# A change to a kernel

A Trainium2 kernel in raw Bass. Each change is traced through the code before it is run; then its result is given, and at the end why.

## The inputs

From the reference program:

~~~python
D_MODEL = 1024
BATCH = 1
SEQ = 512
DEPTH = 1
DEC_BATCH = 8
DEC_SEQ = 4
PAST_LEN = 1024
PAGE_SIZE = 128
NSA_HEADS = 8
NSA_KV = 2
HEAD_DIM = 64
NSA_GROUP = NSA_HEADS // NSA_KV
NSA_W = NSA_HEADS * HEAD_DIM
CMP_STRIDE = 16
CMP_LEN = 2 * CMP_STRIDE
CMP_HID = 128
SEL_BLK = 64
SEL_TOPK = 16
WINDOW = 512
Q_BLOCK = 64
ROPE_THETA = 500000.0
ROPE_DIM = HEAD_DIM // 4
HG_HEADS = 4
HG_DK = 128
HG_DV = 128
HG_W = HG_HEADS * HG_DV
HG_CHUNK = 32
MIX_W = NSA_W + HG_W
MEM_LEN = 256
CA_HEADS = 4
CA_HD = D_MODEL // CA_HEADS
FFN_HID = -(-8 * D_MODEL // (3 * 256)) * 256
IN_SIZES = [NSA_W, 3 * NSA_HEADS] + [NSA_KV * HEAD_DIM] * 6 + [HG_W] * 4
N_IN = sum(IN_SIZES)
EPS = 1e-6
FORCE_SCORE = 1e4
NEG = -1e30
kernel_name = "hymba_nsa_hgrn2_decoder_step"
~~~

The reference program's inputs, by name, type and shape:

~~~text
x_prompt: float32 [1, 512, 1024]
x_sample: float32 [8, 4, 1024]
cache_cmp_k: float32 [1, 80, 128, 2, 64]
cache_cmp_v: float32 [1, 80, 128, 2, 64]
cache_sel_k: float32 [1, 80, 128, 2, 64]
cache_sel_v: float32 [1, 80, 128, 2, 64]
cache_win_k: float32 [1, 8, 512, 2, 64]
cache_win_v: float32 [1, 8, 512, 2, 64]
state_hgrn: float32 [1, 8, 4, 128, 128]
cache_mem_k: float32 [1, 8, 256, 4, 256]
cache_mem_v: float32 [1, 8, 256, 4, 256]
page_table: int32 [8, 8]
mem_prompt: float32 [1, 256, 1024]
norm_mix: float32 [1, 1024]
w_in: float32 [1, 1024, 3352]
cmp_pe_k: float32 [1, 32, 64]
cmp_w1_k: float32 [1, 2048, 128]
cmp_w2_k: float32 [1, 128, 64]
cmp_pe_v: float32 [1, 32, 64]
cmp_w1_v: float32 [1, 2048, 128]
cmp_w2_v: float32 [1, 128, 64]
nsa_out_norm: float32 [1, 512]
hg_lb_logits: float32 [2, 512]
hg_out_norm: float32 [1, 512]
w_out: float32 [1, 1024, 1024]
norm_ca: float32 [1, 1024]
norm_mem: float32 [1, 1024]
ca_wq: float32 [1, 1024, 1024]
ca_wk: float32 [1, 1024, 1024]
ca_wv: float32 [1, 1024, 1024]
ca_wo: float32 [1, 1024, 1024]
norm_ffn: float32 [1, 1024]
ffn_w_gate: float32 [1, 1024, 2816]
ffn_w_up: float32 [1, 1024, 2816]
ffn_w_down: float32 [1, 2816, 1024]
final_norm: float32 [1024]
~~~

## The kernel

This version passes the check below. Parts that the changes do not touch are left out, as marked.

~~~python
from contextlib import ExitStack
import numpy as np
import concourse.bass as bass
from concourse import mybir
F32 = mybir.dt.float32
F32R = mybir.dt.float32r
I32 = mybir.dt.int32
ALU = mybir.AluOpType
ACT = mybir.ActivationFunctionType
AX = mybir.AxisListType.X
P = 128
DM = 1024
KT = DM // P
SEQ = 512
DB, DS = 8, 4
NSMP = DB * DS
TOK = SEQ + NSMP
HALF = TOK // 2
QT = SEQ // P
# ... lines 20 to 22 left out
NH, NG, HD = 8, 2, 64
NR = NH // NG
GW = NG * HD
NSAW = NH * HD
STR = 16
SELB = 64
WIN = 512
CHID = 128
HH, HK = 4, 128
# ... lines 32 to 35 left out
EPS = 1e-6
# ... lines 37 to 46 left out
ARENA = 28100
# ... lines 48 to 50 left out
def constants():
    f = np.float32
    rows = np.arange(P)
# ... lines 54 to 100 left out
def plan():
    ring, last, chunks = [], {}, []
    splits, free, signalled = [], [], [0]
    def item(*n):
        ring.append(n)
    def chunk(*n):
        chunks.append(n)
    def used(*n):
        last[n] = len(ring) - 1
    def half(*n, key=None):
        if key is None:
            signalled[0] += 1
        splits.append(n)
        free.append(("item", key) if key else ("signal", signalled[0]))
    def by_feature(c, n):
        chunk(c, n)
        for m in range(2):
            item(c, 2 * n + m)
            half(c, n, m, key=(c, 2 * n + m))
# ... lines 120 to 192 left out
    for c in ("hf", "hq"):
        for n in range(2):
# ... lines 195 to 197 left out
            if (c, n) == ("hq", 0):
                item("nT")
    item("A", 0, 0)
    item("A", 0, 1)
# ... lines 202 to 228 stand in the diff
        by_feature("wout", n)
    for c in ("wk", "wv"):
        for n in range(4):
            chunk(c, n)
# ... lines 233 to 271 left out
    for n in range(4):
        item("ffd", 2 * n)
        item("ffd", 2 * n + 1)
        for k in range(3):
            chunk("ffd", n, k)
            for m in range(2):
                half("ffd", n, k, m, key=("ffd", 2 * n + m) if k == 2 else None)
    item("sum", 3)
    for tt in range(QT + 1):
        item("y", tt)
# ... lines 282 to 288 stand in the diff
            {n: i for i, n in enumerate(chunks)}, {n: i for i, n in enumerate(splits)}, free,
            {n: i for i, n in enumerate(raws)}, units)
# ... lines 291 to 295 left out
def build(nc, a, out, cat):
    ring, hold, chunk_last, chunks, splits, split_free, raws, units = plan()
    ctx = ExitStack()
    with ctx:
        sems = {}
        def sem(name):
            if name not in sems:
                sems[name] = ctx.enter_context(nc.semaphore(name))
            return sems[name]
        base = {}
        def sb(name, cols):
            base[name] = nc.sbuf_base
            return ctx.enter_context(nc.sbuf_tensor(name, [P, cols], F32))
        RING = [ctx.enter_context(nc.psum_tensor(f"ring{k}", [P, 1024], F32)) for k in range(3)]
        HOLD = ctx.enter_context(nc.psum_tensor("hold", [P, 1024], F32))
        psum_full = sem("psum_full")
        psum_free = [sem(f"psum_free{k}") for k in range(3)]
        hold_full, hold_free = sem("hold_full"), sem("hold_free")
        X = sb("x_res", KT * TOK)[:, :].rearrange("p (k t) -> p k t", k=KT)
        H = sb("h_norm", KT * TOK)[:, :].rearrange("p (k t) -> p k t", k=KT)
        MX = sb("mix", KT * TOK)[:, :].rearrange("p (k t) -> p k t", k=KT)
# ... lines 317 to 319 left out
        ones = sb("ones", P)
# ... lines 321 to 323 left out
        RSTD = sb("rstd", TOK)
        MEAN = sb("mean_square", TOK)
# ... lines 326 to 329 left out
        WH, WL = [ctx.enter_context(nc.sbuf_tensor(n, [P, 2048], F32R))[:, :].rearrange("p (s n) -> p s n", s=2)
                  for n in ("weight_hi", "weight_lo")]
        A = sb("arena", ARENA)
        top = {}
        def take(phase, n, first=None):
            at = top.get(phase, 0) if first is None else first
            top[phase] = at + n
            assert top[phase] <= ARENA, (phase, top[phase])
            return A[:, at:at + n]
# ... lines 339 to 341 left out
        ONT = take("nsa", 5 * NSAW)[:, 0:NR * TOK].rearrange("p (r t) -> p r t", r=NR)
# ... lines 343 to 373 left out
        cS, cPn = [[take("nsa", 64) for _ in range(2)] for _ in range(2)]
        norm_rows = nc.alloc_sbuf_tensor_at("norm_rows", [P, 1024], F32, offset=base["rstd"])[:, :]
# ... lines 376 to 388 stand in the diff
        AS_ = take("hg", HH * NSMP).rearrange("p (h t) -> p h t", h=HH)
        Sst = take("hg", HH * QT * HK).rearrange("p (h c n) -> p h c n", h=HH, c=QT)
        S0 = take("hg", HH * 1024).rearrange("p (h n) -> p h n", h=HH)
        SQN = take("hg", 2 * 1024)
# ... lines 393 to 400 left out
        mst = mst_all.rearrange("p (m n) -> p m n", m=2)
# ... lines 402 to 421 left out
        OPH, OPL = [rounded(n, base[over], KT * TOK).rearrange("p (k t) -> p k t", k=KT)
# ... lines 423 to 440 left out
        mss, msm, mrs, mtm = [small[:, at:at + 2] for at in (204, 206, 208, 210)]
        mem_junk = H.rearrange("p k t -> p (k t)")[:, 4 * TOK:4 * TOK + DM]
# ... lines 443 to 474 left out
        def raw_free(e, name):
# ... lines 476 to 482 left out
            elif rd == 0:
                full(e, ("kvc", 1, 1))
            else:
                e.wait_ge(sem("values_used"), 1)
# ... lines 487 to 492 stand in the diff
            if name[0] in BY_ROWS:
                w = w[:, :].rearrange("p (k n) -> p k n", k=KT)
                return w[:, name[-1] * KH:(name[-1] + 1) * KH], KH, 256, s, c
# ... lines 496 to 499 left out
        def half_of(T, x, kk=KT, cols=P):
            return T[:, x % 2, 0:kk * cols].rearrange("p (k n) -> p k n", k=kk)
        def split_slot_free(e, x):
# ... lines 503 to 507 left out
            else:
                e.wait_ge(sem("half_used"), what)
        class SplitsLo:
            def __init__(self, e, ops, first):
                self.e, self.ops, self.x = e, ops, first
            def upto(self, x):
                while self.x <= x:
                    w, kk, cols, _, _ = split_view(list(splits)[self.x])
                    self.e.wait_ge(sem("weights_hi"), self.x + 1)
                    self.ops.tensor_tensor(half_of(WL, self.x, kk, cols), w,
                                           half_of(WH, self.x, kk, cols).bitcast(F32), ALU.subtract).then_inc(
                                               sem("weights_lo"), 1)
# ... lines 520 to 522 left out
        def full(e, key):
            e.wait_ge(psum_full, ring[key] + 1)
        def evac(e, key):
            e.wait_ge(psum_free[ring[key] % 3], ring[key] // 3 + 1)
        def slot(key):
            return RING[ring[key] % 3]
        def freed(key):
            return psum_free[ring[key] % 3]
        block = ctx.enter_context(nc.Block())
        @block.tensor
        def _(pe):
            mm, tr = nc.tensor.matmul, nc.tensor.transpose
            def open_item(key):
                i = ring[key]
                if i >= 3:
                    pe.wait_ge(psum_free[i % 3], i // 3)
                return RING[i % 3]
            def open_hold(key):
                if hold[key]:
                    pe.wait_ge(hold_free, hold[key])
                return HOLD
# ... lines 544 to 555 left out
            passes = ((0, 0), (0, 1), (1, 0))
            def token_major(name, keys):
# ... lines 558 to 560 left out
                    pe.wait_ge(sem("weights_lo"), x + 1)
# ... lines 562 to 582 left out
                    last.then_inc(psum_full if m else sem("half_used"), 1)
            def nothing(k):
                pass
            def split_product(name, ps, rows, xh, xl, ready, first, final, cols=P):
                x = splits[name]
                pe.wait_ge(sem("weights_lo"), x + 1)
                for i, k in enumerate(rows):
                    ready(k)
                    for p, (pw, px) in enumerate(passes):
                        for hf in range(2):
                            last = mm(ps[0:cols, hf * 512:hf * 512 + HALF],
                                      half_of((WH, WL)[pw], x, KT, cols)[:, i, :],
                                      (xh, xl)[px][:, k, hf * HALF:(hf + 1) * HALF],
                                      start=(first and i == 0 and p == 0), stop=(final and i == len(rows) - 1 and p == 2))
                return last
# ... lines 598 to 624 left out
            pe.wait_ge(sem("ones"), 1)
# ... lines 626 to 849 left out
            def selected_scores(rd):
# ... lines 851 to 853 left out
                for c in range(2):
                    for b in range(4):
                        rows = slice(32 * b, 32 * b + 32)
# ... lines 857 to 932 left out
            for c in ("hf", "hq"):
                for n in range(2):
                    feature_major(c, n)
                    if (c, n) == ("hf", 0):
                        ps = open_item(("nsum",))
                        pe.wait_ge(sem("nsa_sum"), 1)
                        mm(ps[:, 0:SEQ], ones[:, :], SQN[:, 0:SEQ], start=True, stop=True).then_inc(psum_full, 1)
# ... lines 940 to 947 left out
            def level_scores(L):
                if L:
                    pe.wait_ge(sem("levels"), 2 * L - 1)
                else:
                    pe.wait_ge(sem("keys_ready"), 1)
                    for h in range(HH):
                        evac(pe, ("hq", h))
                if LEVELS[L] < DS:
                    if L == 0:
                        open_hold(("As",))
                    ns = NSMP // 2 if L else NSMP
                    for h in range(HH):
                        at = SMP_AT[L] + h * ns
                        last = mm(HOLD[0:NSMP, at:at + ns], hK[:, h, SEQ:TOK], past(hQ[:, h, SEQ:TOK], L),
                                  start=True, stop=True)
                    if L == 2:
                        last.then_inc(hold_full, 1)
                nq = P // 2 if L else P
                for part in range(1 if L else 2):
                    ps = open_item(("A", L) if L else ("A", 0, part))
                    for x in range(HH if L else 2):
                        h = x if L else 2 * part + x
                        for c in range(QT):
# ... lines 971 to 996 stand in the diff
                    evac(pe, ("klT", h))
                    for c in range(QT):
                        at = (x * QT + c) * HK
# ... lines 1000 to 1005 stand in the diff
                pe.wait_ge(sem("scores_done"), 1)
                pe.wait_ge(sem("state_steps"), 8 * (h // 2 + 1))
                pe.wait_ge(sload[h], 16)
                for c in range(QT):
                    cs = slice(c * P, (c + 1) * P)
                    if c:
                        mm(ps[:, cs], Sst[:, h, c - 1, :], hQ[:, h, cs], start=True, stop=False)
                    mm(ps[:, cs], hi[:, c, hs], AP_[:, h, cs], start=(c == 0), stop=True)
                for b in range(DB):
                    mm(ps[:, 512 + DS * b:512 + DS * b + DS], S0[:, h, b * HK:(b + 1) * HK],
                       hQ[:, h, SEQ + DS * b:SEQ + DS * b + DS], start=(b == 0), stop=False, skip_group_check=True)
# ... lines 1017 to 1028 stand in the diff
                for c in range(2):
# ... lines 1030 to 1068 stand in the diff
                if n < HH - 1:
                    sample_state(n + 1)
            pe.wait_ge(sem("mem_normed"), 1)
            for c in ("wk", "wv"):
                for n in range(4):
                    ps = open_item((c, n))
                    for hf in range(2):
                        x = splits[(c, n, hf)]
                        pe.wait_ge(sem("weights_lo"), x + 1)
# ... lines 1078 to 1085 left out
                        last.then_inc(psum_full if hf else sem("half_used"), 1)
# ... lines 1087 to 1132 left out
            def cross_score(i):
                cs = slice(i * P, (i + 1) * P)
# ... lines 1135 to 1190 left out
            for pair in ((0, 2), (4, 6), (1, 3), (5, 7)):
                for b in pair:
                    _, s, c = cross_in("v", b)
# ... lines 1194 to 1223 left out
                                          sem("half_used") if kc < 2 else psum_full, 1)
# ... lines 1225 to 1254 left out
        def halves(ps):
            return ps[:, :].rearrange("p (a t) -> p a t", a=2)[:, :, 0:HALF]
        def two(ap):
            return ap.rearrange("p (a t) -> p a t", a=2)
        def p4(ps, cols=256):
            return ps[:, 0:4 * cols].rearrange("p (t n) -> p t n", t=4)
        @block.scalar
        def _(act):
            fn = nc.scalar.activation
            step = Steps(act, "act_step")
            COPY, EXP = ACT.Copy, ACT.Exp
# ... lines 1266 to 1268 left out
            def copy_out(key, out_, in_):
                full(act, key)
                fn(out_, in_, COPY).then_inc(freed(key), 1)
            rms_count = [0]
            def rsqrt(y, m):
                rms_count[0] += 1
                act.wait_ge(sem("mean_in"), rms_count[0])
                step(fn(y, m, ACT.Ln))
                fn(y, y, EXP, scale=-0.5).then_inc(sem("rsqrt_guess"), 1)
            split_next = [0]
            def split_to(x):
                while split_next[0] <= x:
                    y = split_next[0]
                    w, kk, cols, loaded, c = split_view(list(splits)[y])
                    act.wait_ge(loaded, c)
                    split_slot_free(act, y)
                    fn(half_of(WH, y, kk, cols), w, COPY).then_inc(sem("weights_hi"), 1)
                    split_next[0] += 1
# ... lines 1287 to 1435 left out
            for n in range(len(units)):
# ... lines 1437 to 1450 left out
                for rd in range(2):
                    if n == SMS_AT + 1 + rd:
                        act.wait_ge(sem("smp_cmp_in"), rd + 1)
                        fn(cPn[rd][:, 0:NCB], cS[rd][:, 0:NCB], EXP, bias=snm1[rd][:, 0:1], scale=SCALE,
                           accum_out=sden[rd][:, 0:1]).then_inc(sem("smp_cmp_exp"), 1)
            def sample_exps(rd):
                act.wait_ge(sem("smp_sel_in"), rd + 1)
                fn(sS, sS, EXP, bias=snm1[rd][:, 1:2], scale=SCALE,
                   accum_out=sden[rd][:, 1:2]).then_inc(sem("smp_sel"), 1)
                act.wait_ge(sem("smp_win_in"), rd + 1)
                fn(wS, wS, EXP, bias=snm1[rd][:, 2:3], scale=SCALE,
                   accum_out=sden[rd][:, 2:3]).then_inc(sem("smp_win"), 1)
# ... lines 1463 to 1469 left out
            def keys_in(kind, rd, x):
                if kind == "skT" and rd:
                    act.wait_ge(psum_full, ring[("Sw", 0)] + 1)
                elif kind == "wkT":
                    act.wait_ge(hold_full, hold[("Ss", rd)] + 1)
# ... lines 1475 to 1487 left out
            act.wait_ge(hold_free, hold[("o", QT - 1)] + 1)
            fn(SQN.rearrange("p (r t) -> p r t", r=NR), ONT[:, :, 0:SEQ], ACT.Square).then_inc(sem("nsa_squares"), 1)
            split_to(splits[("hf", 1, 0)])
            act.wait_ge(sem("smp_o"), 2)
            def forget(h):
                key = ("hf", h)
                full(act, key)
                fn(two(hK[:, h, :]), halves(slot(key)), EXP, scale=-1.0).then_inc(freed(key), 1)
                split_to(splits[("hf", 0, 0)] + h + 2)
                evac(act, key)
                sigmoid(hK[:, h, :], sem("forget_sigmoid"))
# ... lines 1499 to 1506 left out
            fn(XKB[0:NSMP, 0:NSAW], osmp, ACT.Square, accum_out=ss[0:NSMP, QT:QT + 1]).then_inc(sem("smp_squares"), 1)
            rsqrt(rs5[0:NSMP, QT:QT + 1], sm5[0:NSMP, QT:QT + 1])
# ... lines 1509 to 1563 stand in the diff
                full(act, ("mT", k // 4))
                fn(MNH[:, k, :], slot(("mT", k // 4))[:, k % 4 * MEM:(k % 4 + 1) * MEM], COPY,
# ... lines 1566 to 1627 left out
            fn(yP, HOLD[:, 0:MEM], EXP, bias=msc[:, 0:1], scale=CSCALE,
               accum_out=msc[:, 1:2]).then_inc(hold_free, 1)
# ... lines 1630 to 1687 left out
        def _(dve):
            v = nc.vector
            tt_, ts, stt, cp = v.tensor_tensor, v.tensor_scalar, v.scalar_tensor_tensor, v.tensor_copy
# ... lines 1691 to 1701 left out
            def refine(y, m, t):
                rms_count[0] += 1
                dve.wait_ge(sem("rsqrt_guess"), rms_count[0])
                step(tt_(t, y, y, ALU.mult))
                step(tt_(t, t, m, ALU.mult))
                step(ts(t, t, -0.5, 1.5, ALU.mult, ALU.add))
                step(tt_(y, y, t, ALU.mult))
# ... lines 1709 to 1715 left out
                dve.sem_inc(sem("mean_in"), 1)
# ... lines 1717 to 1751 left out
            dve.sem_inc(sem("mean_in"), 1)
# ... lines 1753 to 2039 left out
            dve.sem_inc(sem("mean_in"), 1)
# ... lines 2041 to 2048 left out
            dve.sem_inc(sem("nsa_ready"), 1)
# ... lines 2050 to 2057 left out
            def total(L):
                _, _, pairs, _ = spans(L)
                return tt_(T[L][:, :, 0:pairs.shape[2]], pairs[:, :, :, 0], pairs[:, :, :, 1], ALU.mult)
            def widen(L):
                q, k, pairs, shape = spans(L)
                dve.wait_ge(sem("levels"), 2 * L - 1)
                tt_(q, q, pairs[:, :, :, 0:1].broadcast_to(shape), ALU.mult).then_inc(sem("levels"), 1)
                tt_(k, k, pairs[:, :, :, 1:2].broadcast_to(shape), ALU.mult).then_inc(sem("levels"), 1)
            step(total(1))
            m = cst("hmask")[:, 0:P]
            for part in range(2):
                key = ("A", 0, part)
                full(dve, key)
                tt_(AP_[:, 2 * part:2 * part + 2, :].rearrange("p h (c n) -> p (h c) n", c=QT),
                    slot(key)[:, :].rearrange("p (x n) -> p x n", x=2 * QT), bc(m, 1, 2 * QT),
                    ALU.mult).then_inc(freed(key), 1)
            hq_flat, hf_flat = [x.rearrange("p h t -> p (h t)") for x in (hQ, hF)]
            tt_(hq_flat, hq_flat, hf_flat, ALU.mult).then_inc(sem("levels"), 1)
            evac(dve, ("A", 0, 0))
            evac(dve, ("A", 0, 1))
            def take_scores(L):
                key, bl = ("A", L), LEVELS[L]
                m = cst("hmask")[:, P + (L - 1) * P // 2:P + L * P // 2].bitcast(I32)
                m = m.rearrange("p (k n) -> p k n", n=bl).unsqueeze(1).broadcast_to([P, HH * QT, P // (2 * bl), bl])
                acc = past(AP_.rearrange("p h t -> p (h t)"), L).rearrange("p (x k) n -> p x k n", x=HH * QT)
                data = slot(key)[:, :].rearrange("p (x k n) -> p x k n", x=HH * QT, n=bl)
                v.copy_predicated(acc, m, data).then_inc(freed(key), 1)
                evac(dve, key)
            def take_sample_scores():
                dve.wait_ge(hold_full, hold[("As",)] + 1)
# ... lines 2088 to 2090 left out
                for L in (1, 2):
# ... lines 2092 to 2098 left out
                    if L == 2:
                        ins.then_inc(hold_free, 1)
                        dve.wait_ge(hold_free, hold[("As",)] + 1)
                    else:
                        step(ins)
            def out_gate(h):
# ... lines 2105 to 2133 stand in the diff
                    dve.wait_ge(sem("state_steps"), 8 * p + 2 * c)
                    for x in range(2):
                        h, at = 2 * p + x, (x * QT + c) * HK
                        if c:
                            ins = stt(Sst[:, h, c, :], Sst[:, h, c - 1, :], T[7][:, h, c:c + 1],
                                      slot(key)[:, at:at + HK], ALU.mult, ALU.add)
                        else:
                            ins = cp(Sst[:, h, 0, :], slot(key)[:, at:at + HK])
# ... lines 2142 to 2190 stand in the diff
                    dve.wait_ge(sem("mem_hi"), k // 2 * 2 + 2)
                    key = ("mT", k // 4)
                    ins = stt(MNL[:, k, :], slot(key)[:, k % 4 * MEM:(k % 4 + 1) * MEM], GV[:, V_MEM + k:V_MEM + k + 1],
                              MNH[:, k, :].bitcast(F32), ALU.mult, ALU.subtract)
                    if k % 4 == 3:
                        ins.then_inc(freed(key), 1)
                        evac(dve, key)
                    else:
                        step(ins)
                dve.sem_inc(sem("mem_normed"), 1)
                dve.sem_inc(sem("dve_phase"), 1)
# ... lines 2202 to 2208 stand in the diff
                    if name == "ffd":
                        ts(MX[:, m, :], X[:, m, :], GV[:, V_FIN + m:V_FIN + m + 1], None, ALU.mult).then_inc(
# ... lines 2211 to 2215 left out
                    if name == "wout" and m == 6:
                        dve.wait_ge(sem("weights_lo"), WK)
# ... lines 2218 to 2223 left out
            def keys_out(x, *parts):
                for u in parts:
# ... lines 2226 to 2229 left out
                    cp(KT4[2 * (x % 2) + u], slot(key)[:, :]).then_inc(freed(key), 1)
            def cross_max(i):
# ... lines 2232 to 2237 left out
                ts(xnm[:, x], xmx[:, x], -CSCALE, None, ALU.mult).then_inc(sem("cross_max"), 1)
# ... lines 2239 to 2326 left out
            dve.sem_inc(sem("mean_in"), 1)
# ... lines 2328 to 2334 left out
        def _(pool):
            g = nc.gpsimd
            g.memset(ss, 0.0).then_inc(sem("sums_cleared"), 1)
            g.memset(ones[:, :], 1.0).then_inc(sem("ones"), 1)
# ... lines 2339 to 2401 left out
            pool.sem_inc(sem("t_stored"), 1)
# ... lines 2403 to 2414 left out
            def values_diag(h):
                if h >= 2:
                    pool.wait_ge(hold_full, hold[("dSs", h - 2)] + 1)
# ... lines 2418 to 2420 left out
            def state_scaled(h):
                full(pool, ("o", h))
                x = S0[:, h, :].rearrange("p (b e) -> p b e", b=DB)
                g.tensor_tensor(x, x, bc(T[2][:, h, SEQ // DS:TOK // DS], 2, HK), ALU.mult).then_inc(
# ... lines 2425 to 2429 left out
            for n in range(2):
                for b in range(DB):
                    rows = (WIN - DS) * GW
                    src = a["cache_win_" + "kv"[n]].rearrange("l b t g d -> (l b) (t g d)")[b, DS * GW:WIN * GW]
# ... lines 2434 to 2441 stand in the diff
            pool.wait_ge(sem("state_steps"), 16)
            g.dma_start(out["p_hgrn"][0, 0].rearrange("h d e -> d h e"), Sst[:, :, QT - 1, :]).then_inc(
# ... lines 2444 to 2453 left out
            pool.sem_inc(sem("store_phase"), 1)
            pool.wait_ge(sem("dve_phase"), 2)
            g.memset(qbc.rearrange("p k b n -> p (k b n)"), 0.0).then_inc(sem("cross_cleared"), 1)
            for c, name, src in (("wk", "p_mem_k", mst), ("wv", "p_mem_v", mv)):
                if c == "wv":
                    pool.wait_ge(sem("weights_lo"), WQ)
# ... lines 2460 to 2471 left out
            pool.sem_inc(sem("store_phase"), 1)
# ... lines 2473 to 2475 left out
        def _(sp):
# ... lines 2477 to 2497 left out
            order = list(chunks)
            def weights(name):
# ... lines 2500 to 2507 left out
                        sp.wait_ge(sem("weights_lo"), max(x for name_, x in splits.items() if name_[:-1] == before_) + 1)
                dst, loaded, _ = wsl(name)
                if name[0] == "wout":
                    dst, cs = dst.rearrange("p (k n) -> p k n", k=KT), slice(256 * name[1], 256 * name[1] + 256)
# ... lines 2512 to 2562 left out
            sp.wait_ge(hold_full, hold[("o", QT - 1)] + 1)
# ... lines 2564 to 2569 left out
            sp.wait_ge(hold_full, hold[("PV", 0)] + 1)
# ... lines 2571 to 2577 left out
                sp.dma_start(scr_o[DS * b:DS * b + DS, :].rearrange("t (h d) -> h t d", h=NH),
                             oacc[32 * (b - 4):32 * (b - 4) + 32, 512:576]).then_inc(sem("smp_o_out1"), 16)
# ... lines 2580 to 2593 stand in the diff
            for c in order[out_at + 2:out_at + 7]:
                weights(c)
# ... lines 2596 to 2647 left out
~~~

## The check

Each version is built for the chip and then run in the instruction-level simulator with its race detector on. The run must end, and the outputs must be finite and agree with the reference within bounds. A version can fail by a data race, a semaphore race, a deadlock, NaN or inf, wrong values, a read of memory that it has not written, or a refusal by the build. The simulator fills memory that was never written with NaN and refuses most reads of bytes that still belong to an earlier tile. The race detector takes semaphore waits and drains, with what follows from them, as order. Queue order serves between TensorE's matmuls and transposes, except in the row-tile case below; on another engine it does not order a compute instruction's write after an earlier compute instruction's read, whatever the distance. It also counts as data races, when nothing orders them, two engines on one PSUM bank and 32-partition quadrant, reads included; two matmuls from different row tiles of one tiling mode into one bank and quadrant; and two Pool instructions in which different Q7 cores both read or both write the same 16 partitions, the cores being counted from each operand's start partition. A wait on an engine's compute instruction covers its earlier compute instructions. Most reads of SBUF or PSUM bytes last written under another tensor's name are refused, padding included.

## Change 1, to the kernel above

~~~diff
--- before.py
+++ after.py
@@ -202,27 +202,28 @@
     for n, c in enumerate(("hi0", "hi1")):
         chunk(c)
         item(c, "p")
-        item(c, "s")
         half(c, 0)
-        half(c, 1, key=(c, "s"))
-        item("A", n + 1)
+        half(c, 1)
+        for L in range(3 * n + 1, 3 * n + 4):
+            item("A", L)
     for m in range(HH):
         if m % 2 == 0:
             chunk("hg", m // 2)
         item("hg", m)
         half("hg", m // 2, m % 2, key=("hg", m))
-        item("A", m + 3)
-    item("A", 7)
+        if m == 0:
+            item("A", 7)
+        elif m < 3:
+            item("klT", 2 * m - 2)
+            item("klT", 2 * m - 1)
+        if m > 1:
+            item("dS", m - 2)
     for h in range(HH):
-        item("klT", h)
-    item("dS", 0)
-    item("dS", 1)
-    item("o", 0)
-    for h in range(HH):
-        if h + 1 < HH:
-            item("o", h + 1)
-        item("osum", h)
-    by_feature("wout", 0)
+        item("o", h)
+    chunk("wout", 0)
+    for m in range(2):
+        item("wout", m)
+        half("wout", 0, m)
     for n in range(2):
         item("mT", n)
     for n in range(1, 4):
@@ -282,7 +283,8 @@
     hold = [("h",) + x for x in CGROUPS] + [("o", i) for i in range(QT)]
     for rd in range(2):
         hold += [("Ss", rd), ("PV", rd)]
-    hold += [("As",)] + [("dSs", h) for h in range(HH)] + [("cS",), ("cO",)]
+    hold += [("As",), ("osum",)] + [("rows", h) for h in range(HH)]
+    hold += [("dSs", h) for h in range(HH)] + [("cS",), ("cO",)]
     raws = [("c", kv, n) for kv, g4 in CGROUPS for n in group_tiles(kv, g4)]
     raws += [(k, rd, b) for rd in range(2) for k in ("sk", "sv") for b in range(4)]
     return ({n: i for i, n in enumerate(ring)}, {n: i for i, n in enumerate(hold)}, last,
@@ -376,13 +378,17 @@
         KV = [RAW[:, x, :] for x in range(RAWS)] + [XKB[:, 2048:3072], XKB[:, 3072:4096],
                                                     HXA[:, 0:1024], norm_rows]
         WKV = [x.rearrange("p r t -> p (r t)")[:, 512 * b:512 * (b + 1)] for x in (qT, qrT) for b in range(4)]
-        kltok = A[:, 0:HH * 640].rearrange("p (h c n) -> p h c n", h=HH, c=5)
         hi = take("hg", 5 * 512).rearrange("p (t n) -> p t n", t=5)
-        T = [None] + [take("hg", HH * n).rearrange("p (h n) -> p h n", h=HH)
-                      for n in (TOK // 2, TOK // 4, SEQ // 8, SEQ // 16, SEQ // 32, SEQ // 64, SEQ // 128)]
-        RS = [RSTD[:, :], take("hg", TOK)]
-        MN = [MEAN[:, :], take("hg", TOK)]
+        T = [None] * 8
+        for L, n in ((2, TOK // 4), (7, SEQ // 128)):
+            T[L] = take("hg", HH * n).rearrange("p (h n) -> p h n", h=HH)
         hsc = take("hg", TOK)
+        kl_at = top["hg"]
+        kltok = A[:, kl_at:kl_at + HH * 640].rearrange("p (h c n) -> p h c n", h=HH, c=5)
+        for L, n in ((1, TOK // 2), (3, SEQ // 8), (4, SEQ // 16), (5, SEQ // 32), (6, SEQ // 64)):
+            T[L] = take("hg", HH * n).rearrange("p (h n) -> p h n", h=HH)
+        take("hg", 2 * TOK)
+        assert top["hg"] >= kl_at + HH * 640
         hK, hQ, hF, hG = [take("hg", HH * TOK).rearrange("p (h t) -> p h t", h=HH) for _ in range(4)]
         T[0] = hF
         AP_ = take("hg", HH * SEQ).rearrange("p (h t) -> p h t", h=HH)
@@ -487,6 +493,10 @@
         def past(ap, L):
             w = 2 * LEVELS[L]
             return ap.rearrange("p (k w) -> p k w", w=w)[:, :, w // 2:w] if L else ap
+        def values_smp(n):
+            return HOLD[0:NSMP, 512 + n * 256:768 + n * 256]
+        def values_smp_full(e, n):
+            e.wait_ge(sem("half_used"), split_free[splits[(f"hi{n}", 1)]][1])
         BY_ROWS, KH = ("cmp", "sel", "win", "q0", "q1", "hi0", "hi1", "wk", "wv"), KT // 2
         def split_view(name):
             w, s, c = wsl(name[:-1])
@@ -971,26 +981,55 @@
                             cs, at = slice(c * P, (c + 1) * P), (x * QT + c) * nq
                             last = mm(ps[:, at:at + nq], hK[:, h, cs], past(hQ[:, h, cs], L), start=True, stop=True)
                     last.then_inc(psum_full, 1)
+            def values_product(n):
+                name = f"hi{n}"
+                ps = open_item((name, "p"))
+                for m in range(2):
+                    x = splits[(name, m)]
+                    pe.wait_ge(sem("weights_lo"), x + 1)
+                    w = [half_of(T_, x, KH, 256) for T_ in (WH, WL)]
+                    for tt in range(QT):
+                        for k in range(KH):
+                            for i, (pw, px) in enumerate(passes):
+                                last = mm(ps[:, tt * 256:(tt + 1) * 256],
+                                          (OPH, OPL)[px][:, m * KH + k, tt * P:(tt + 1) * P], w[pw][:, k, :],
+                                          start=(m == 0 and k == 0 and i == 0 and tt % 2 == 0),
+                                          stop=(m == 1 and k == KH - 1 and i == 2), skip_group_check=True)
+                            if m == 0 and tt == 0 and k == 0:
+                                last.then_inc(psum_full, 1)
+                            if m == 1 and tt == QT - 1 and k == KH - 1:
+                                last.then_inc(sem("values_full"), 1)
+                            yield
+                    if n == 1 and m == 0:
+                        pe.wait_ge(sem("values_in"), 1)
+                    for k in range(KH):
+                        for i, (pw, px) in enumerate(passes):
+                            last = mm(values_smp(n), (OPH, OPL)[px][:, m * KH + k, SEQ:TOK], w[pw][:, k, :],
+                                      start=(m == 0 and k == 0 and i == 0),
+                                      stop=(m == 1 and k == KH - 1 and i == 2), skip_group_check=True)
+                        if k == KH - 1:
+                            last.then_inc(sem("half_used"), 1)
+                        yield
             level_scores(0)
-            for n, c in enumerate(("hi0", "hi1")):
-                token_major(c, [(c, "p"), (c, "s")])
-                level_scores(n + 1)
-            for m in range(HH):
-                split_product(("hg", m // 2, m % 2), open_item(("hg", m)), range(KT), OPH, OPL, nothing,
-                              True, True).then_inc(psum_full, 1)
-                level_scores(m + 3)
-            level_scores(7)
-            pe.wait_ge(sem("levels"), 15)
-            for h in range(HH):
+            for n, steps in enumerate(((20, 10, 10), (13, 13, 14))):
+                product = values_product(n)
+                for j, count in enumerate(steps):
+                    for _ in range(count):
+                        next(product, None)
+                    if j == 2:
+                        next(product, None)
+                    level_scores(3 * n + j + 1)
+            def keys_to_rows(h):
+                pe.wait_ge(sem("levels"), 15)
                 ps = open_item(("klT", h))
                 for tt in range(QT + 1):
                     at, n = token_tiles(tt)
                     last = tr(ps[0:n, tt * P:(tt + 1) * P], hK[:, h, at:at + n], ident)
                 last.then_inc(psum_full, 1)
-            for c in ("hi0", "hi1"):
-                evac(pe, (c, "p"))
-                evac(pe, (c, "s"))
-            for p in range(2):
+            def state_sums(p):
+                if p == 0:
+                    evac(pe, ("hi0", "p"))
+                    evac(pe, ("hi1", "p"))
                 ps = open_item(("dS", p))
                 for x in range(2):
                     h = 2 * p + x
@@ -1000,6 +1039,16 @@
                         last = mm(ps[:, at:at + HK], kltok[:, h, c, :], hi[:, c, h * HK:(h + 1) * HK],
                                   start=True, stop=True)
                 last.then_inc(psum_full, 1)
+            for m in range(HH):
+                split_product(("hg", m // 2, m % 2), open_item(("hg", m)), range(KT), OPH, OPL, nothing,
+                              True, True).then_inc(psum_full, 1)
+                if m == 0:
+                    level_scores(7)
+                elif m < 3:
+                    keys_to_rows(2 * m - 2)
+                    keys_to_rows(2 * m - 1)
+                if m > 1:
+                    state_sums(m - 2)
             def hg_output(h):
                 hs = slice(h * HK, (h + 1) * HK)
                 ps = open_item(("o", h))
@@ -1017,12 +1066,22 @@
                 mm(ps[:, 512:TOK], hi[0:NSMP, QT, hs], AS_[0:NSMP, h, :], start=False, stop=True,
                    skip_group_check=True).then_inc(psum_full, 1)
             def hg_sum(h):
-                ps = open_item(("osum", h))
+                if h == 0:
+                    open_hold(("osum",))
+                    pe.wait_ge(sem("values_in"), 2)
                 pe.wait_ge(sem("o_squares"), h + 1)
                 for hf in range(2):
-                    last = mm(ps[:, hf * 512:hf * 512 + HALF], ones[:, :], hK[:, h, hf * HALF:(hf + 1) * HALF],
-                              start=True, stop=True)
-                last.then_inc(psum_full, 1)
+                    last = mm(HOLD[32 * h:32 * h + 32, hf * 512:hf * 512 + HALF], ones[:, 0:32],
+                              hK[:, h, hf * HALF:(hf + 1) * HALF], start=True, stop=True)
+                if h == HH - 1:
+                    last.then_inc(hold_full, 1)
+            def rows_of_norm(h):
+                open_hold(("rows", h))
+                pe.wait_ge(sem("hg_rstd"), 1)
+                for hf in range(2):
+                    last = mm(HOLD[:, hf * 512:hf * 512 + HALF], ones[32 * h:32 * h + 1, :],
+                              RSTD[32 * h:32 * h + 1, hf * HALF:(hf + 1) * HALF], start=True, stop=True)
+                last.then_inc(hold_full, 1)
             def sample_state(h):
                 open_hold(("dSs", h))
                 pe.wait_ge(sem("v_diag"), h + 1)
@@ -1030,39 +1089,55 @@
                     last = mm(HOLD[:, c * 512:(c + 1) * 512], kltok[0:NSMP, h, QT, :],
                               Vbd[0:NSMP, h % 2, c * 512:(c + 1) * 512], start=True, stop=True)
                 last.then_inc(hold_full, 1)
-            hg_output(0)
-            for h in range(HH):
-                if h + 1 < HH:
-                    hg_output(h + 1)
-                hg_sum(h)
-            sample_state(0)
-            def mixed(k):
-                pe.wait_ge(sem("mixed"), k + 1)
-            first = {}
-            for rows in (range(6), (6,), (7,)):
-                for m in range(2):
-                    x = splits[("wout", 0, m)]
-                    if rows[0] == 0:
-                        first[m] = open_item(("wout", m))
-                        pe.wait_ge(sem("weights_lo"), x + 1)
-                    for k in rows:
-                        mixed(k)
-                        for i, (pw, px) in enumerate(passes):
-                            for hf in range(2):
-                                last = mm(first[m][:, hf * 512:hf * 512 + HALF], half_of((WH, WL)[pw], x)[:, k, :],
-                                          (OPH, OPL)[px][:, k, hf * HALF:(hf + 1) * HALF],
-                                          start=(k == 0 and i == 0), stop=(k == KT - 1 and i == 2),
-                                          skip_group_check=True)
-                    if rows[0] == KT - 1:
-                        last.then_inc(psum_full, 1)
-            pe.wait_ge(sem("mem_scaled"), 2)
-            for n in range(2):
+            def mem_t(n):
+                pe.wait_ge(sem("mem_scaled"), 2)
                 ps = open_item(("mT", n))
                 for k in range(4):
                     for m in range(2):
                         last = tr(ps[:, k * MEM + m * P:k * MEM + (m + 1) * P],
                                   mst[:, m, (4 * n + k) * P:(4 * n + k + 1) * P], ident)
                 last.then_inc(psum_full, 1)
+            first = {}
+            def out_rows(m, k):
+                x = splits[("wout", 0, m)]
+                if k == 0:
+                    first[m] = open_item(("wout", m))
+                    pe.wait_ge(sem("weights_lo"), x + 1)
+                pe.wait_ge(sem("mixed"), k + 1)
+                for i, (pw, px) in enumerate(passes):
+                    for hf in range(2):
+                        last = mm(first[m][:, hf * 512:hf * 512 + HALF], half_of((WH, WL)[pw], x)[:, k, :],
+                                  (OPH, OPL)[px][:, k, hf * HALF:(hf + 1) * HALF],
+                                  start=(k == 0 and i == 0), stop=(k == KT - 1 and i == 2), skip_group_check=True)
+                if k in (0, KT - 1):
+                    last.then_inc(sem("half_used") if k else psum_full, 1)
+            hg_output(0)
+            hg_output(1)
+            hg_sum(0)
+            hg_output(2)
+            hg_sum(1)
+            hg_output(3)
+            hg_sum(2)
+            out_rows(0, 0)
+            hg_sum(3)
+            for k in range(1, 4):
+                out_rows(0, k)
+            for k in range(4):
+                out_rows(1, k)
+            rows_of_norm(0)
+            mem_t(0)
+            rows_of_norm(1)
+            rows_of_norm(2)
+            for m in range(2):
+                out_rows(m, 4)
+            rows_of_norm(3)
+            for k in (5, 6):
+                for m in range(2):
+                    out_rows(m, k)
+            sample_state(0)
+            for m in range(2):
+                out_rows(m, 7)
+            mem_t(1)
             for n in range(4):
                 if n:
                     feature_major("wout", n)
@@ -1509,55 +1584,62 @@
             act.sem_inc(sem("act_phase"), 1)
             for h in range(HH):
                 copy_out(("hq", h), two(hQ[:, h, :]), halves(slot(("hq", h))))
-                split_to(splits[("hq", 0, 0)] + h + 2)
+                if h < 2:
+                    split_to(splits[("hq", 0, 0)] + h + 2)
+            split_to(splits[("hi0", 1)])
             for n in range(2):
-                kp, ks_ = (f"hi{n}", "p"), (f"hi{n}", "s")
+                kp = (f"hi{n}", "p")
                 cs = slice(n * 256, (n + 1) * 256)
                 x = splits[(f"hi{n}", 0)]
                 split_to(x + 2)
-                copy_out(kp, hi[:, 0:QT, cs], p4(slot(kp)))
+                act.wait_ge(sem("values_full"), n + 1)
+                fn(hi[:, 0:QT, cs], p4(slot(kp)), COPY).then_inc(freed(kp), 1)
                 split_to(x + 3)
-                copy_out(ks_, hi[0:NSMP, QT, cs], slot(ks_)[0:NSMP, 0:256])
+                values_smp_full(act, n)
+                fn(hi[0:NSMP, QT, cs], values_smp(n), COPY).then_inc(sem("values_in"), 1)
             act.wait_ge(sem("forget_used"), 1)
+            def mixed_hi(k):
+                fn(OPH[:, k, :], MX[:, k, :] if k >= 4 else ONT[:, k, :], COPY).then_inc(sem("mixed_hi"), 1)
+            def keys_to_rows(h):
+                key = ("klT", h)
+                full(act, key)
+                step(fn(kltok[:, h, 0:QT, :], slot(key)[:, 0:512].rearrange("p (c n) -> p c n", c=4), COPY))
+                fn(kltok[0:NSMP, h, QT, :], slot(key)[0:NSMP, 512:640], COPY).then_inc(freed(key), 1)
             for h in range(HH):
                 key = ("hg", h)
                 full(act, key)
                 step(fn(two(hG[:, h, :]), halves(slot(key)), EXP, scale=-1.0))
                 fn(two(hF[:, h, :]), halves(slot(key)), COPY).then_inc(freed(key), 1)
                 split_to(splits[("hg", 0, 0)] + h + 2)
+                if h == 2:
+                    keys_to_rows(2)
+                    keys_to_rows(3)
+                if h == HH - 1:
+                    act.wait_ge(sem("nsa_ready"), 1)
+                    for f in range(4):
+                        mixed_hi(f)
                 evac(act, key)
                 sigmoid(hG[:, h, :], sem("gate_sigmoid"))
-            def mixed_hi(k):
-                fn(OPH[:, k, :], MX[:, k, :] if k >= 4 else ONT[:, k, :], COPY).then_inc(sem("mixed_hi"), 1)
-            act.wait_ge(sem("nsa_ready"), 1)
-            for f in range(4):
-                mixed_hi(f)
-            act.wait_ge(sem("mixed"), 4)
-            for h in range(HH):
-                key = ("klT", h)
-                full(act, key)
-                step(fn(kltok[:, h, 0:QT, :], slot(key)[:, 0:512].rearrange("p (c n) -> p c n", c=4), COPY))
-                fn(kltok[0:NSMP, h, QT, :], slot(key)[0:NSMP, 512:640], COPY).then_inc(freed(key), 1)
-            act.wait_ge(sem("mem_in"), 16)
-            for m in range(2):
-                fn(mem_junk, mst[:, m, :], ACT.Square, accum_out=mss[:, m:m + 1]).then_inc(sem("mem_squares"), 1)
-                act.wait_ge(sem("mem_squares"), m + 1)
-            rsqrt(mrs, msm)
+                if h == 1:
+                    keys_to_rows(0)
+                    keys_to_rows(1)
             def out_squares(h):
                 key = ("o", h)
                 full(act, key)
                 fn(hK[:, h, :], slot(key)[:, 0:TOK], ACT.Square).then_inc(sem("o_squares"), 1)
-            out_squares(0)
-            out_squares(1)
             for h in range(HH):
-                rsqrt(RS[h % 2], MN[h % 2])
-                if h + 2 < HH:
-                    out_squares(h + 2)
-                if h:
-                    act.wait_ge(sem("hg_out"), h)
-                    mixed_hi(3 + h)
-            act.wait_ge(sem("hg_out"), HH)
-            mixed_hi(3 + HH)
+                out_squares(h)
+                if h == 2:
+                    act.wait_ge(sem("mem_in"), 16)
+                    for m in range(2):
+                        fn(mem_junk, mst[:, m, :], ACT.Square, accum_out=mss[:, m:m + 1]).then_inc(
+                            sem("mem_squares"), 1)
+                        act.wait_ge(sem("mem_squares"), m + 1)
+                    rsqrt(mrs, msm)
+            rsqrt(RSTD[:, :], MEAN[:, :])
+            for h in range(HH):
+                act.wait_ge(hold_free, hold[("rows", h)] + 1)
+                mixed_hi(4 + h)
             for k in range(KT):
                 if k % 4 == 0:
                     split_to(splits[("wout", 1, k // 4)])
@@ -2105,29 +2187,24 @@
                 G = hG[:, h, :]
                 dve.wait_ge(sem("gate_sigmoid"), h + 1)
                 step(tt_(G, G, hF[:, h, :], ALU.mult))
-            for L in range(1, 7):
+            for L in range(1, 8):
                 full(dve, ("A", L))
                 widen(L)
                 take_scores(L)
-                step(total(L + 1))
+                if L < 7:
+                    step(total(L + 1))
                 if L == 1:
                     dve.sem_inc(sem("forget_used"), 1)
                 if L == 2:
                     take_sample_scores()
-                if L >= 3:
-                    out_gate(L - 3)
-            dve.sem_inc(sem("gates_ready"), 1)
+            dve.sem_inc(sem("scores_done"), 1)
+            out_gate(0)
+            out_gate(1)
             def mixed_lo(k):
                 dve.wait_ge(sem("mixed_hi"), k + 1)
                 tt_(OPL[:, k, :], MX[:, k, :] if k >= 4 else ONT[:, k, :], OPH[:, k, :].bitcast(F32),
                     ALU.subtract).then_inc(sem("mixed"), 1)
-            for f in range(4):
-                mixed_lo(f)
-            full(dve, ("A", 7))
-            widen(7)
-            take_scores(7)
-            dve.sem_inc(sem("scores_done"), 1)
-            for p in range(2):
+            def state_scan(p):
                 key = ("dS", p)
                 full(dve, key)
                 for c in range(QT):
@@ -2142,49 +2219,49 @@
                         ins.then_inc(sem("state_steps"), 1)
                 dve.wait_ge(sem("state_steps"), 8 * p + 8)
                 dve.sem_inc(freed(key), 1)
+            state_scan(0)
+            out_gate(2)
+            state_scan(1)
+            for f in range(4):
+                mixed_lo(f)
+            out_gate(3)
+            dve.sem_inc(sem("gates_ready"), 1)
             def out_taken(h):
                 key = ("o", h)
                 dve.wait_ge(sem("o_squares"), h + 1)
                 stt(MX[:, 4 + h, :], slot(key)[:, 0:TOK], GV[:, V_HG + h:V_HG + h + 1], hG[:, h, :], ALU.mult,
                     ALU.mult).then_inc(freed(key), 1)
-            def out_mean(h):
-                key = ("osum", h)
-                full(dve, key)
-                ts(two(MN[h % 2]), halves(slot(key)), 1.0 / HK, EPS, ALU.mult, ALU.add).then_inc(freed(key), 1)
-                evac(dve, key)
-                dve.sem_inc(sem("mean_in"), 1)
             def out_scaled(h):
-                refine(RS[h % 2], MN[h % 2], hsc)
-                evac(dve, ("o", h))
-                tt_(MX[:, 4 + h, :], MX[:, 4 + h, :], RS[h % 2], ALU.mult).then_inc(sem("hg_out"), 1)
+                dve.wait_ge(hold_full, hold[("rows", h)] + 1)
+                tt_(two(MX[:, 4 + h, :]), two(MX[:, 4 + h, :]), halves(HOLD), ALU.mult).then_inc(hold_free, 1)
             def state_new(h):
                 dve.wait_ge(hold_full, hold[("dSs", h)] + 1)
                 dve.wait_ge(sem("state_scaled"), h + 1)
                 tt_(S0[:, h, :], S0[:, h, :], HOLD[:, :], ALU.add).then_inc(hold_free, 1)
                 dve.wait_ge(hold_free, hold[("dSs", h)] + 1)
                 dve.sem_inc(sem("state_new"), 1)
+            for h in range(3):
+                out_taken(h)
             dve.wait_ge(sem("mem_squares"), 2)
             step(ts(msm, mss, 1.0 / DM, EPS, ALU.mult, ALU.add))
             dve.sem_inc(sem("mean_in"), 1)
-            out_taken(0)
             refine(mrs, msm, mtm)
             for m in range(2):
                 ts(mst[:, m, :], mst[:, m, :], mrs[:, m:m + 1], None, ALU.mult).then_inc(sem("mem_scaled"), 1)
-            out_taken(1)
-            out_mean(0)
-            out_taken(2)
-            out_mean(1)
+            out_taken(3)
+            dve.wait_ge(hold_full, hold[("osum",)] + 1)
+            ts(two(MEAN[:, :]), halves(HOLD), 1.0 / HK, EPS, ALU.mult, ALU.add).then_inc(hold_free, 1)
+            dve.wait_ge(hold_free, hold[("osum",)] + 1)
+            dve.sem_inc(sem("mean_in"), 1)
+            refine(RSTD[:, :], MEAN[:, :], hsc)
+            dve.sem_inc(sem("hg_rstd"), 1)
+            for h in range(HH):
+                evac(dve, ("o", h))
             out_scaled(0)
-            out_taken(3)
-            out_mean(2)
-            mixed_lo(4)
-            out_scaled(1)
-            out_mean(3)
-            mixed_lo(5)
-            out_scaled(2)
-            mixed_lo(6)
-            out_scaled(3)
-            mixed_lo(7)
+            for h in range(1, HH):
+                out_scaled(h)
+                mixed_lo(3 + h)
+            mixed_lo(3 + HH)
             state_new(0)
             def memory_lo():
                 for k in range(KT):
@@ -2202,7 +2279,10 @@
             def residual(name, n_norm):
                 for m in range(KT):
                     key = (name, m)
-                    full(dve, key)
+                    if name == "wout" and m < 2:
+                        dve.wait_ge(sem("half_used"), split_free[splits[("wout", 0, m)]][1])
+                    else:
+                        full(dve, key)
                     tt_(two(X[:, m, :]), two(X[:, m, :]), halves(slot(key)), ALU.add).then_inc(freed(key), 1)
                     evac(dve, key)
                     square(n_norm, m)
@@ -2434,8 +2514,7 @@
                     dst = out["s_win_" + "kv"[n]].rearrange("l b t g d -> (l b) (t g d)")[b, 0:rows]
                     g.dma_start(dst.rearrange("(a n) -> a n", a=16),
                                 src.rearrange("(a n) -> a n", a=16)).then_inc(sem("win_out"), 16)
-            for c in ("hi0", "hi1"):
-                evac(pool, (c, "s"))
+            pool.wait_ge(sem("values_in"), 2)
             values_diag(0)
             values_diag(1)
             lo.upto(splits[("wout", 0, 1)])
@@ -2580,14 +2659,14 @@
             sp.wait_ge(sem("smp_o_out0"), 16 * 4)
             sp.wait_ge(sem("smp_o_out1"), 16 * 4)
             sp.dma_start(osmp, scr_o).then_inc(sem("smp_o_in"), 16)
-            for c in order[chunks[("hq", 1)]:chunks[("hi0",)]]:
+            for c in order[chunks[("hq", 1)]:chunks[("hi1",)] + 1]:
                 weights(c)
             for e in ("act_phase", "dve_phase"):
                 sp.wait_ge(sem(e), 1)
             out_at = chunks[("wout", 0)]
             for h in range(HH):
                 state(h)
-            for c in order[chunks[("hi0",)]:out_at + 2]:
+            for c in order[chunks[("hg", 0)]:out_at + 2]:
                 weights(c)
             sp.wait_ge(sem("gates_ready"), 1)
             sp.dma_start(mst, a["mem_prompt"][0].rearrange("(m p) n -> p m n", p=P)).then_inc(sem("mem_in"), 16)
~~~

### Trace

1. Hunks in order.
- plan: the hi "s" items go; A is reordered; klT, dS and o are interleaved; osum leaves the ring; both hi halves and the first two wout halves become half_used signals.
- hold: gains osum and rows 0..3 after As.
- Arena: T reordered, kltok moved, RS and MN pairs dropped.
- Helpers values_smp (HOLD columns 512..1023) and values_smp_full.
- PE: values_product generator, hg loop, hg_sum into HOLD, rows_of_norm, out_rows.
- ACT, DVE: order follows; new values_full, values_in, hg_rstd.
- Pool waits values_in. SP loads hi0 and hi1 earlier.

2. Does the ring order match PE? Let hi0p = i. Plan: A1 i+1, A2 i+2, A3 i+3, hi1p i+4, A4..A6 i+5..i+7, hg0 i+8, A7 i+9, hg1 i+10, klT0 and klT1 i+11 and i+12, hg2 i+13, klT2 and klT3 i+14 and i+15, dS0 i+16, hg3 i+17, dS1 i+18, o0..o3 i+19..i+22, wout0 i+23, wout1 i+24, mT0 i+25, mT1 i+26. PE opens in that order: m=2 runs hg2, keys_to_rows(2), (3), state_sums(0); the tail has `out_rows(0, 0)`, then `out_rows(1, 0)`, `mem_t(0)`, `mem_t(1)`.

3. Is psum_full still in order when items close late? hi0p increments on its first K-tile (tt=0, k=0), before A1. wout0 increments at k=0 and at k=7 goes to half_used. Consumers of those items do not use `full`: ACT waits `values_full`; residual m<2 waits `split_free[...]`. Signals run hi0 m0, m1, hi1 m0, m1, wout m0, m1; PE increments half_used in that order. The count holds.

4. Generator length: per m, 4*4=16 yields plus 4 sample yields, so 40. n=0 takes 20+10+10, n=1 takes 13+13+14. All 40 bodies run before A3 or A6. A3 shares hi0p's slot and opens after the product ends; ACT frees it after `values_full`. A6 (i+7) likewise follows hi1p (i+4).

5. Accumulation bits: tt 0,1 fill one bank, tt 2,3 the other; `start` only at tt%2==0 on the first matmul. The PSUM page says first_mm clears the whole bank's bits, so tt=1 overwrites, then adds. The sample group lies in HOLD's second bank. The As scores need 4*32+4*16+4*16=256 columns if packed from 0; SMP_AT is left out. That would be the first bank, so start there leaves the sample group alone. Before hi1's start, `pe.wait_ge(sem("values_in"), 1)` orders ACT's read of hi0.

6. HOLD before osum: `open_hold(("osum",))` waits for As freed, and `values_in` 2 covers ACT's reads. hg_sum writes quadrant h with M=32; each start clears its own quadrant only. One hold_full comes at h=3, after all four.

7. rows_of_norm reads partition 32h from `ones` and RSTD, both row 32h, K=1, N=272. Are different row tiles writing one bank a race? For h=1, open_hold waits for rows 0 freed by DVE's `out_scaled(0)`, which waited hold_full. The two hf writes go to separate banks. sample_state(0) waits for rows 3 freed. Closed by open_hold. Bases 0, 32, 64, 96 are legal tile positions on the TensorE page.

8. RSTD content: all 128 rows of MEAN come from HOLD's four quadrants, so row 32h holds head h's mean. refine ends in a `step`, then hg_rstd. rms_count is mem then hg on both engines; the old five calls became two on each.

9. Arena: old total 4*532 + 2*544 + 544 = 3760 columns. New: 560 + 544 + 1568 + 1088 = 3760. hK onward stays put; kltok's 2560 fits in 2656. It overlaps T1, T3..T6. The last reader is widen(7), on T6. keys_to_rows waits levels 15, which is 1+2*7, before the transposes, and ACT writes only after their psum_full. T2 and T7, still needed by Pool and state_scan, are outside.

10. hg_output reads `hi[0:NSMP, QT, hs]` with no values_in wait of its own. `evac(pe, ("klT", h))` waits on an ACT copy issued after both values_in copies, and a wait on a compute instruction covers earlier compute instructions on that engine. Ordered.

11. Is OPH overwritten too early? ACT's mixed_hi 0..3 comes after `full(act, ("hg", 3))`, PE's last read of the old OPH. DVE's mixed_lo waits mixed_hi. The dropped `mixed` 4 wait fits kltok's former place at A[0:2560], where ONT lies; kltok is off it now. out_squares overwrites hK after o's full, past all transposes and scores.

12. Deadlock, middle: ACT at h=1 waits klT0; PE needs levels 15; DVE's loop to L=7 needs A7, issued before hg1, and waits for no gate meanwhile. klT2 needs klT0 freed by ACT at h=1; hg3 needs klT2 freed at ACT h=2, before the sigmoid. DVE state_scan(0) needs dS0, its slot freed from hg2. state_scan(1), mixed_lo, out_gate(3) follow; ACT issues mixed_hi before the fourth sigmoid. No cycle.

13. Deadlock, tail: gates_ready leads to mst, mem_in, and ACT squares after out_squares(2). DVE has done out_taken(0..2), so o3's slot is free. out_squares(3) follows rsqrt(mrs), fed by DVE's msm. wout0 needs o1, wout1 o2, mT0 o3, all released by out_taken. out_rows(.,4) needs mixed 5: rows 0 and 1 scaled, both issued. rows 3 comes before k=5,6,7. mT1 needs wout0 taken by residual; the dispatch of memory_lo is in left-out lines, yet mT1 already reused wout0's slot in the earlier ring. ACT's split of wout(1,0) waits half_used from k=7, after mixed_hi(7).

14. out_scaled has one PSUM input and writes MX in place after evac of o. ACT's mixed_hi(4+h) waits the matching hold_free. mixed_lo(4..7) follows each. mem_junk lands before mixed_hi(4), after hg3.

15. SP: slices hq1..hi1, hg0..wout1, then out_at+2 onward cover every chunk once. wsl's buffers are left out; the weights_lo wait inside `weights` travels with the loads. Pool's values_in 2 replaces evac of both "s" items.

16. Nothing found fails. Riskiest is kltok over T1 and T3..T6, closed by `pe.wait_ge(sem("levels"), 15)`; next is sample values in HOLD, closed by values_in. Residual doubt lies in left-out lines: wsl placement, where mst lies, SMP_AT. The forecast is that the version passes.

Verdict before the run: it passes the check (chance of passing: 80 in 100).

### Result

The version passed the check. It also gave the right result on a Trainium2 chip.

## Why change 1 passed

A near version failed with a data race:

~~~text
PsumBankConflict: PSUM bank conflict (core 0): Activation READ(ring1) and the earlier PE WRITE(ring1) both use PSUM bank 2, partitions 0-31, and nothing orders them: the earlier instruction is PE instruction #2320 and engine Activation is only synchronized with PE instructions through #2301.
Prior Instruction I-2784 :  PE Matmult out=[dt.float32@ring1_set+256:[[1024, 128], [1, 256]]] in=[dt.float32r@weight_hi_set+512:[[2048, 128], [1, 256]], dt.float32r@operand_hi_52_set+3392:[[4352, 128], [1, 128]]] start_tensor_calc=False stop_tensor_calc=False tile_size=(128, 128) tile_position=(0, 0) 
[cut]
~~~

From that version to this one:

~~~diff
--- before.py
+++ after.py
@@ -221,5 +221,8 @@
     for h in range(HH):
         item("o", h)
-    by_feature("wout", 0)
+    chunk("wout", 0)
+    for m in range(2):
+        item("wout", m)
+        half("wout", 0, m)
     for n in range(2):
         item("mT", n)
@@ -993,11 +996,15 @@
                                           start=(m == 0 and k == 0 and i == 0 and tt % 2 == 0),
                                           stop=(m == 1 and k == KH - 1 and i == 2), skip_group_check=True)
+                            if m == 0 and tt == 0 and k == 0:
+                                last.then_inc(psum_full, 1)
                             if m == 1 and tt == QT - 1 and k == KH - 1:
-                                last.then_inc(psum_full, 1)
+                                last.then_inc(sem("values_full"), 1)
                             yield
+                    if n == 1 and m == 0:
+                        pe.wait_ge(sem("values_in"), 1)
                     for k in range(KH):
                         for i, (pw, px) in enumerate(passes):
                             last = mm(values_smp(n), (OPH, OPL)[px][:, m * KH + k, SEQ:TOK], w[pw][:, k, :],
-                                      start=(n == 0 and m == 0 and k == 0 and i == 0),
+                                      start=(m == 0 and k == 0 and i == 0),
                                       stop=(m == 1 and k == KH - 1 and i == 2), skip_group_check=True)
                         if k == KH - 1:
@@ -1103,6 +1110,6 @@
                                   (OPH, OPL)[px][:, k, hf * HALF:(hf + 1) * HALF],
                                   start=(k == 0 and i == 0), stop=(k == KT - 1 and i == 2), skip_group_check=True)
-                if k == KT - 1:
-                    last.then_inc(psum_full, 1)
+                if k in (0, KT - 1):
+                    last.then_inc(sem("half_used") if k else psum_full, 1)
             hg_output(0)
             hg_output(1)
@@ -1586,5 +1593,6 @@
                 x = splits[(f"hi{n}", 0)]
                 split_to(x + 2)
-                copy_out(kp, hi[:, 0:QT, cs], p4(slot(kp)))
+                act.wait_ge(sem("values_full"), n + 1)
+                fn(hi[:, 0:QT, cs], p4(slot(kp)), COPY).then_inc(freed(kp), 1)
                 split_to(x + 3)
                 values_smp_full(act, n)
@@ -2272,5 +2280,8 @@
                 for m in range(KT):
                     key = (name, m)
-                    full(dve, key)
+                    if name == "wout" and m < 2:
+                        dve.wait_ge(sem("half_used"), split_free[splits[("wout", 0, m)]][1])
+                    else:
+                        full(dve, key)
                     tt_(two(X[:, m, :]), two(X[:, m, :]), halves(slot(key)), ALU.add).then_inc(freed(key), 1)
                     evac(dve, key)
~~~

The riskiest place is the values product: its PSUM tile is opened first, but `level_scores` items are issued between its K-tiles. `full` waits for psum_full to reach `ring[key] + 1`, a bare count, so it proves completion only if increments come in ring order.

The near version incremented psum_full at the product's last tile. A1's increment came after 20 of 40 steps and met the count for hi0, so `copy_out(kp, ...)` could read an unfinished tile. The message fits: operand offset 3392 is 6*544+128, hence m=1, k=2, tt=1, and output column 256 is tt=1. That is step 26 counting from 0, in the ten steps after A1 if the chunk is hi0. The message does not name the chunk, but its gap of 19 fits hi0: six three-pass steps after A1's last matmul, then this write, whereas hi1's step 26 follows A5. ACT was ordered only through #2301, the write is #2320.

This version gives psum_full the first K-tile, keeping the count in order, and ACT instead holds at `act.wait_ge(sem("values_full"), n + 1)`, incremented by the last tile. The wout pair gets the same treatment with half_used, because mT0's increment comes before wout0's end; no message shows a fault there. The rule is the code's counting plus the message's bank rule, which the PSUM page supports for the chip.

The trace in hindsight. The forecast was right. Step 3 decided it: it saw that late-closing items needed other signals and named `values_full` and half_used; step 5 closed the sample tile with `values_in`. Step 1 is false in "klT, dS and o are interleaved": o0..o3 stand together, i+19 to i+22, after dS1, as step 2 counts. Recounts agree elsewhere: 40 steps, 3760 arena columns, kltok 2560 within 2656, levels 15, mT0 in o3's slot. Step 16 ranked the kltok overlap riskiest, while the near run failed at step 3's place. Steps 5 (`SMP_AT`), 9 (T6 as widen(7)'s source; `spans` is left out), 11 (where ONT starts), 13 (`memory_lo`'s call) and 15 (`wsl`) rested on left-out lines; the pass settles those doubts for this check.

To carry over. When work on one accumulating PSUM tile is interleaved with later ring items that share one counting semaphore, check that increments still come in ring order and that the tile's reader waits on a signal from its last matmul.
